# Macaron transformer block with top-k sparse paged attention, convolution and FFNs

A Trainium2 kernel in Tile, and a series of changes to it. Each change is traced through the code, then its result is given.

The kernel runs 32 sample and 512 prompt tokens, held transposed in `self.x` as eight chunks of 128 features by 544 columns, through a gated feed-forward layer, a mixer of top-k sparse attention and short convolution, and a second feed-forward layer. Weights are streamed by `nc.sync.dma_start` into three rotating tags of `WB` = 3 slots each. TensorE accumulates each product over its chunks in PSUM units, with `strips` splitting the 128 output partitions into `CT` column strips. VectorE and ScalarE empty the units, and GpSimd does the power for the norms and the cache gathers. Data dependences and slot releases order the engines, and `keep_in_program_order` additionally holds chosen instructions in the order in which the code writes them.

## The inputs

The reference program's inputs, by name, type and shape:

~~~text
x_prompt: float32 [1, 512, 1024]
x_sample: float32 [8, 4, 1024]
cache_k: float32 [1, 320, 128, 2, 64]
cache_v: float32 [1, 320, 128, 2, 64]
cache_idx_k: float32 [1, 320, 128, 64]
cache_conv: float32 [1, 8, 2, 512]
page_table: int32 [8, 32]
ffn1_norm: float32 [1, 1024]
ffn1_w_gate: float32 [1, 1024, 2816]
ffn1_w_up: float32 [1, 1024, 2816]
ffn1_w_down: float32 [1, 2816, 1024]
mix_norm: float32 [1, 1024]
w_in: float32 [1, 1024, 2888]
conv_w: float32 [1, 3, 512]
conv_b: float32 [1, 512]
q_norm: float32 [1, 64]
k_norm: float32 [1, 64]
w_out: float32 [1, 1024, 1024]
ffn2_norm: float32 [1, 1024]
ffn2_w_gate: float32 [1, 1024, 2816]
ffn2_w_up: float32 [1, 1024, 2816]
ffn2_w_down: float32 [1, 2816, 1024]
~~~

## The kernel

This version passes the check below. Parts that the changes do not touch are left out, as marked.

~~~python
import heapq
from contextlib import ExitStack
import numpy as np
import concourse.bass as bass
from concourse import mybir
F32 = mybir.dt.float32
BF16 = mybir.dt.bfloat16
F16 = mybir.dt.float16
I32 = mybir.dt.int32
I16 = mybir.dt.int16
U16 = mybir.dt.uint16
AF = mybir.ActivationFunctionType
ALU = mybir.AluOpType
AX = mybir.AxisListType
PSUM = bass.MemoryType.PSUM
D, DFF, NS, NP = 1024, 2816, 32, 512
T = NS + NP
HT = T // 2
HALVES = ((0, HT), (HT, T))
TILES = ((0, NS + 256), (NS + 256, T))
KC = D // 128
EPS = 1e-6
BLOCKS = [(0, 8), (8, 16), (16, 22)]
BIG = 1e30
FILL = -1.5e38
TAKEN = -3.0e38
K_P, K_S = 128, 256
NSEG, NEXT = 1024, 32
SCW = NSEG + NEXT
KV = 4
F1 = 0.8
F2 = 3.6
DEEP = 2
WARM = (28, 8, 4, 0)
FIRST = 5000
SQ = ''
GN = ''
SADD = 1
YRP = 0
NQB = 4
PWP = ()
WB = 3
CT = 4
CW = 128 // CT
NKB = 3
KS = [3, 3, 2]
GROUPS = (0, 1, 2, 5, 3)
START = 13
RATIO = 1.5
ON_ACT = ('qT', 'qiT', 'qbi', 'kiT')
ROPE = 'qkij'
PINNED = 'BQK'
LGD = 2
KTB = 3
PSC = 1
LAG = {'e': 1500, 'A': 5000, 'B': 250, 'S': -1000, 'I': 500, 'Q': -500, 'K': 1500, 'L': 0, 'D': 0, 'V': 500, 'P': 500, 's': -500, 'c': 3000, 'w': 500}
PLAN = {'e': (20, 2), 'A': (60, 0.26), 'S': (0, 0.51), 'Q': (11, 0.87), 'K': (48, 3.36), 'L': (61, 0.99), 'B': (40, 0.43), 'I': (129, 4.87), 'V': (35, 0.22), 'D': (170, 2.24), 'c': (188, 23.23)}
PLAN2 = {'s': (0, 14.75), 'c': (16, 8.66), 'D': (47, 0.11), 'P': (44, 7.25), 'w': (135, 10.89)}
C_Q, C_K, C_QI, C_KI = 1536, 2048, 2304, 2816
IDX_SCALE = float(np.float32(64 ** -0.5 * 8 ** -0.5))
def host_consts():
# ... lines 62 to 86 left out
    c["main"] = np.concatenate([np.eye(128), cs, tri, np.tile(np.eye(NS), (4, 1)), valid, vfill, oneh, pat, search, (p % 4)[:, None]], axis=1).astype(np.float32)
# ... lines 88 to 105 left out
_C = host_consts()
NMAIN = _C["main"].shape[1]
class Trunk:
    def __init__(self, tc, ins, outs):
        self.tc, self.nc, self.i, self.o = tc, tc.nc, ins, outs
        self.pin = False
        self.held = []
        self.streams = {}
        self.slot = 0
        self.busy = self.running = None
        self.done = set()
    def mm(self, *args, **kw):
        ins = self.nc.tensor.matmul(*args, **kw)
        return self.tc.keep_in_program_order(ins) if self.pin else ins
    def tp(self, *args):
        ins = self.nc.tensor.transpose(*args)
        return self.tc.keep_in_program_order(ins) if self.pin else ins
    def wunit(self, name):
        return self.ps.tile([128, 2, 512], F32, name=name, tag="w", bufs=2)
    def sunit(self, name):
        return self.ps.tile([128, 512], F32, name=name, tag="s", bufs=1)
    def funit(self, name):
        return self.ps.tile([128, 512], F32, name=name, tag="f", bufs=2)
    def tunit(self, name):
        return self.ps.tile([128, 512], F32, name=name, tag="t", bufs=1)
    def copy(self, key, out, in_):
        if key in ON_ACT:
            self.nc.scalar.activation(out, in_, AF.Copy)
        else:
            self.nc.vector.tensor_copy(out, in_)
    def stream(self, srcs, n, m, slot=None):
        if slot is None:
            slot, self.slot = self.slot, (self.slot + 1) % 3
        st = self.sp.tile([128, n * m], F32, name="wst", tag=f"wst{slot}", bufs=WB)
        stv = st.rearrange("p (a b) -> p a b", a=n)
        for dst, src in srcs(stv):
            self.nc.sync.dma_start(dst, src)
        return stv
    def cols(self, w, c0, m, k0=0, nk=KC, slot=None):
        wv = w.rearrange("(k p) n -> p k n", p=128)
        def srcs(stv):
            return [(stv, wv[:, k0:k0 + nk, c0:c0 + m])]
        return self.stream(srcs, nk, m, slot)
    def strips(self, out, w, act, start, stop, pin=None):
        for j in range(0, 128, CW):
            ins = self.nc.tensor.matmul(out[j:j + CW], w[:, j:j + CW], act, start=start, stop=stop)
            if pin or pin is None and self.pin:
                self.tc.keep_in_program_order(ins)
    def wmm(self, unit, w, act, cuts=HALVES, which=(0, 1)):
        n = w.shape[1]
        for k in range(n):
            for i in which:
                c0, c1 = cuts[i]
                self.strips(unit[:, i, :c1 - c0], w[:, k, :], act[:, k, c0:c1], k == 0, k == n - 1, False)
    def fmm(self, name, w, act):
        for c0, c1 in HALVES:
            u = self.funit(name)
            for k, a in enumerate(act):
                self.strips(u[:, :HT], w[:, k, :], a[:, c0:c1], k == 0, k == len(act) - 1)
            yield slice(c0, c1), u[:, :HT]
    def scaled(self, c, gcol, cols=slice(0, T)):
        if c % 2:
            return self.nc.vector.tensor_scalar(self.xa[:, c, cols], self.x[:, c, cols], gcol, None, op0=ALU.mult)
        return self.nc.scalar.activation(self.xa[:, c, cols], self.x[:, c, cols], AF.Copy, scale=gcol)
    def new_act(self):
        self.xa = self.xp.tile([128, KC, T], F32, name="xa", tag="xa", bufs=1)
    def chunks(self):
        return [self.xa[:, k, :] for k in range(KC)]
    def sumsq(self, c, cs=slice(0, T)):
        nc = self.nc
        if c == 0:
            self.S = self.sm.tile([128, T], F32, name="S", tag="S", bufs=1)
            nc.scalar.activation(self.S, self.x[:, c, :], AF.Square)
        else:
            if cs.start == 0:
                self.sq = self.sm.tile([128, T], F32, name="sq", tag="sq", bufs=1)
            nc.scalar.activation(self.sq[:, cs], self.x[:, c, cs], AF.Square)
            if SADD or c < KC - 1:
                nc.vector.tensor_add(self.S[:, cs], self.S[:, cs], self.sq[:, cs])
    def ntile(self, i):
        return (0, NS) if i == 0 else (NS + 128 * (i - 1), 128)
    def rms(self, ssq):
        nc = self.nc
        ms = self.sm.tile([128, 5], F32, name="ms", tag="ms", bufs=2)
        nc.vector.memset(ms, 1.0)
        nc.scalar.activation(ms[:NS, 0:1], ssq[:NS, 0:1], AF.Copy, scale=1.0 / D, bias=EPS)
        nc.scalar.activation(ms[:, 1:5], ssq[:, 1:5], AF.Copy, scale=1.0 / D, bias=EPS)
        self.rn = self.sm.tile([128, 5], F32, name="rn", tag="rn", bufs=2)
        nc.gpsimd.tensor_tensor(self.rn, ms, self.mhalf.to_broadcast([128, 5]), op=ALU.pow)
    def rms_from_S(self):
        u = self.sunit("ssq")
        for i in range(5):
            c0, n = self.ntile(i)
            if SADD:
                self.nc.tensor.matmul(u[:n, i:i + 1], self.S[:, c0:c0 + n], self.ones, start=True, stop=True)
            else:
                self.nc.tensor.matmul(u[:n, i:i + 1], self.S[:, c0:c0 + n], self.ones, start=True, stop=False)
                self.nc.tensor.matmul(u[:n, i:i + 1], self.sq[:, c0:c0 + n], self.ones, start=False, stop=True)
        self.rms(u)
    def spread(self):
        nc = self.nc
        u, v = self.sunit("rb"), self.tunit("rb0")
        for i in range(5):
            r, c0, n = (v, 0, NS) if i == 0 else (u, 128 * (i - 1), 128)
            nc.tensor.transpose(r[:, c0:c0 + n], self.rn[:n, i:i + 1].to_broadcast([n, 128]), self.ident[:n, :n])
        self.R = self.sm.tile([128, T], F32, name="R", tag="R", bufs=1)
        nc.vector.tensor_copy(self.R[:, NS:], u)
        nc.scalar.activation(self.R[:, :NS], v[:, :NS], AF.Copy)
    def ffn(self, wg, wu, wd, done, late=False):
        nc = self.nc
        wdv = wd.rearrange("(f p) n -> p f n", p=128)
        def hidden(f, G, U):
            t, s, u = (fp.tile([128, T], F32, name=n, tag=n, bufs=2) for n in ("t", "ts", "u"))
            def scale(dst, src):
                if isinstance(src, list):
                    for cs, p in src:
                        nc.vector.tensor_mul(dst[:, cs], p, self.R[:, cs])
                else:
                    nc.vector.tensor_mul(dst.rearrange("p (a b) -> p a b", a=2), src[:, :, :HT], self.R.rearrange("p (a b) -> p a b", a=2))
# ... lines 225 to 228 left out
        with self.tc.tile_pool(name="ffn", bufs=1) as fp:
            for f0, f1 in BLOCKS:
                nf = f1 - f0
                h = fp.tile([128, 8, T], F32, name="h", tag="h", bufs=1)
                for f in range(f0, f1):
                    if f == 0 and not late:
                        first = self.begin_units()
                        continue
                    gp = self.cols(wg, f * 128, 128)
                    if f == 1:
                        self.spread()
                        G = list(self.fmm("G", gp, self.chunks()))
                        hidden(0, *first)
                    else:
                        G = self.wunit("G")
                        self.wmm(G, gp, self.xa)
                    if f == 0:
                        self.rms_from_S()
                    U = self.wunit("U")
                    self.wmm(U, self.cols(wu, f * 128, 128), self.xa)
                    if f == 0:
                        first = G, U
                    else:
                        hidden(f, G, U)
                    if f == 2 and not late:
                        self.begin_rest()
                end = f1 == BLOCKS[-1][1]
                for c in range(KC):
                    parts = self.stream(lambda stv: [(stv, wdv[:, f0:f1, c * 128:(c + 1) * 128])], nf, 128)
                    if end and c == KC - 1:
                        for i, (c0, c1) in enumerate(TILES):
                            Y = self.wunit("Y")
                            self.wmm(Y, parts, h, TILES, (i,))
                            if late and i == 0:
                                done(c - 1)
                            xc = self.x[:, c, c0:c1]
                            nc.vector.scalar_tensor_tensor(xc, Y[:, i, :c1 - c0], 0.5, xc, op0=ALU.mult, op1=ALU.add)
                            done(c, i)
                    else:
                        Y = self.wunit("Y")
                        self.wmm(Y, parts, h)
                        if end and late and c:
                            done(c - 1)
                        xc = self.x[:, c, :].rearrange("p (a b) -> p a b", a=2)
                        nc.vector.scalar_tensor_tensor(xc, Y[:, :, :HT], 0.5, xc, op0=ALU.mult, op1=ALU.add)
                        if end and not late:
                            done(c)
    def begin(self):
        nc, tc, i = self.nc, self.tc, self.i
        cp = self.cp
        main = cp.tile([128, NMAIN], F32, name="main")
# ... lines 280 to 294 left out
        self.ones = cp.tile([128, 1], F32, name="ones")
        nc.vector.memset(self.ones, 1.0)
        self.mhalf = cp.tile([128, 1], F32, name="mhalf")
        nc.vector.memset(self.mhalf, -0.5)
        warm = cp.tile([128, 1], F32, name="warm")
        nc.scalar.activation(warm, self.mhalf, AF.Silu)
        self.par = cp.tile([128, 40], F32, name="par")
        self.x = cp.tile([128, KC, T], F32, name="x")
        self.new_act()
    def begin_units(self):
        nc, tc, i = self.nc, self.tc, self.i
        with tc.tile_pool(name="init", bufs=1) as ip, tc.high_priority(offset=FIRST):
            zero = ip.tile([128, 128], BF16, name="zero")
            nc.vector.memset(zero, 0.0)
            pn = ip.tile([8, 128], F32, name="pn")
            ssq = self.sm.tile([128, 5], F32, name="ssq0", tag="ssq0", bufs=1)
            xn = [ip.tile([128, D], F32, name=f"xn{t}") for t in range(5)]
            flips = {}
            pin = self.tc.keep_in_program_order
            def load(t):
                n = NS if t == 0 else 128
                src = i["x_sample"].rearrange("b t d -> (b t) d") if t == 0 else i["x_prompt"][0, 128 * (t - 1):128 * t, :]
                pin(nc.sync.dma_start(xn[t][:n], src))
            def weights(w, n):
                slot, self.slot = self.slot, (self.slot + 1) % 3
                st = self.sp.tile([128, KC, 128], F32, name="wst", tag=f"wst{slot}", bufs=WB)
                wv = w[0].rearrange("(k p) n -> p k n", p=128)
                def run(k0, k1):
                    pin(nc.sync.dma_start(st[:, k0:k1], wv[:, k0:k1, 0:128]))
                    return st
                return [lambda a=a: run(a * KC // n, (a + 1) * KC // n) for a in range(n)]
            def flip(t):
                _, n = self.ntile(t)
                for h in range(2):
                    flips[t, h] = (self.funit("xT") if t != 1 else self.wunit("xT")[:, 0]).rearrange("p (a b) -> p a b", a=4)
                    for c in range(4):
                        pin(nc.tensor.transpose(flips[t, h][:, c, :n], xn[t][:n, (4 * h + c) * 128:(4 * h + c + 1) * 128], self.ident[:n, :n]))
            def turn(t, act=()):
                c0, n = self.ntile(t)
                for h in range(2):
                    dst, src = self.x[:, 4 * h:4 * h + 4, c0:c0 + n], flips[t, h][:, :, :n]
                    if h in act:
                        pin(nc.scalar.activation(dst, src, AF.Copy))
                    else:
                        pin(nc.vector.tensor_copy(dst, src))
            def squares(t):
                junk = ip.tile([128, D], F32, name="junk", tag="junk", bufs=1)
                _, n = self.ntile(t)
                pin(nc.scalar.activation(junk[:n], xn[t][:n], AF.Square, accum_out=ssq[:n, t:t + 1]))
            def parts(hf, c0, c1):
                for c in range(c0, c1):
                    pin(self.scaled(c, self.par[:, c:c + 1], slice(*TILES[hf])))
            pin(nc.sync.dma_start(pn, i["ffn1_norm"].rearrange("o (k p) -> (o k) p", p=128)))
            load(0)
            load(1)
# ... lines 350 to 356 left out
            def warm(n):
                for _ in range(n):
                    pin(nc.tensor.matmul(junk_ps[:, :128], zero, zero, start=True, stop=True))
            def mms(unit, w, hf):
                c0, c1 = TILES[hf]
                for k in range(KC):
                    self.strips(unit[:, hf, :c1 - c0], w[:, k, :], self.xa[:, k, c0:c1], k == 0, k == KC - 1, True)
            warm(WARM[0])
            u = self.sunit("parT")
            pin(nc.tensor.transpose(u[:, :8], pn, self.ident[:8, :8]))
            pin(nc.vector.tensor_copy(self.par[:, :8], u[:, :8]))
            flip(0)
            turn(0)
# ... lines 370 to 381 left out
            G, U = self.wunit("G"), self.wunit("U")
# ... lines 383 to 392 left out
            self.rms(ssq)
        return [[(slice(c0, c1), u[:, n, :c1 - c0]) for n, (c0, c1) in enumerate(TILES)] for u in (G, U)]
    def begin_rest(self):
        nc, i, cp = self.nc, self.i, self.cp
        def load(dst, src):
            self.tc.keep_in_program_order(nc.gpsimd.dma_start(dst, src))
        load(self.main[:, 128:], i["c_main"][:, 128:])
        pn = self.sm.tile([32, 128], F32, name="pn2", tag="sq", bufs=1)
# ... lines 401 to 404 left out
        u = self.sunit("parT")
        nc.tensor.transpose(u[:, :32], pn, self.ident[:32, :32])
        nc.vector.tensor_copy(self.par[:, 8:], u[:, :32])
        pt = cp.tile([128, 8], I32, name="ptab")
        for r in range(4):
            load(pt[r::4, :], i["page_table"].rearrange("b n -> n b"))
        self.gq = cp.tile([128, 64], F32, name="gq")
        self.gk = cp.tile([128, 64], F32, name="gk")
        load(self.gq, i["q_norm"].to_broadcast([128, 64]))
        load(self.gk, i["k_norm"].to_broadcast([128, 64]))
        self.ii = cp.tile([128, 2, 8], I32, name="ii")
        self.ik = cp.tile([128, 4, 8], I32, name="ik")
        base = cp.tile([128, 8], F32, name="pbase")
# ... lines 418 to 422 left out
    def nat(self, i, wparts, m):
        c0, rows = self.ntile(i)
        u = self.funit("nat")
        n = 0
        for w in wparts:
            for k in range(w.shape[1]):
                if i:
                    self.strips(u[:, :m], self.xa[:, n, c0:c0 + rows], w[:, k, :], n == 0, n == KC - 1)
# ... lines 431 to 433 left out
                else:
                    j = 32 * (n % 4)
                    self.mm(u[j:j + 32, :m], self.xa[:, n, :NS], w[:, k, :], start=n < 4, stop=n >= KC - 4)
                    n += 1
                    if n in (2, 4):
# ... lines 439 to 442 left out
        for c, tag in ((0, "nq"), (256, "nk")):
            w = min(m - c, 256)
            if w > 0:
                t = self.np_.tile([128, 4 if c == 0 else 2, 64], F32, name="part", tag=tag, bufs=NQB if c == 0 else NKB).rearrange("p a b -> p (a b)")
                self.nc.scalar.activation(t[:, :w], u[:, c:c + w], AF.Copy)
                self.mm(v[:NS, c:c + w], self.fold, t[:, :w], start=True, stop=True)
        return v
    def rope(self, v, i, n, nh, kind):
        nc = self.nc
        cs = self.cs
        t1 = self.np_.tile([128, 4, 16], F32, name="rp1", tag="rp1", bufs=2)
        t2 = self.np_.tile([128, 4, 16], F32, name="rp2", tag="rp2", bufs=2)
        def bc(a, b):
            return cs[:n, i, a:b][:, None, :].to_broadcast([n, nh, b - a])
# ... lines 457 to 461 left out
    def qknorm(self, v, n, nh, gain, kind):
        nc = self.nc
        sq = self.np_.tile([128, 4, 64], F32, name="qsq", tag="qsq", bufs=1)
# ... lines 465 to 468 left out
        ms = self.np_.tile([128, 4], F32, name="qms", tag="qms", bufs=2)
        nc.vector.tensor_reduce(ms[:n, :nh], sq[:n, :nh], axis=AX.X, op=ALU.add)
        nc.vector.tensor_scalar(ms[:n, :nh], ms[:n, :nh], 1.0 / 64, EPS, op0=ALU.mult, op1=ALU.add)
        rs = self.np_.tile([128, 4], F32, name="qrs", tag="qrs", bufs=2)
# ... lines 473 to 479 left out
    def load_half(self, pieces, m, ks=(4, 4), slots=(0, 1)):
        wv = self.i["w_in"][0].rearrange("(k p) n -> p k n", p=128)
        parts, k0 = [], 0
        for n in ks:
            parts.append(self.stream(lambda stv: [(stv[:, :, a:a + w], wv[:, k0:k0 + n, c:c + w]) for a, c, w in pieces], n, m, slots[len(parts)]))
            k0 += n
        return parts
    def later(self, f, depth):
        if f:
            self.held.append(f)
        while len(self.held) > depth:
            self.held.pop(0)()
    def idx_group(self, g, i, parts, depth=0):
# ... lines 493 to 497 left out
        q = self.np_.tile([128, 4, 64], F32, name="nq", tag="nq", bufs=NQB)
# ... lines 499 to 504 left out
            def turn():
                w = self.sunit("qiS")
                for h in range(4):
                    self.tp(w[:, h * 32:(h + 1) * 32], dup[:, h].rearrange("p a b -> p (a b)"), self.ident[:NS, :NS])
                for rr in range(2):
                    self.copy("qbi", self.qbi[64 * rr:64 * rr + 64, :, rr, :, 4 * g:4 * g + 4],
                                          w[64 * rr:64 * rr + 64, :128].rearrange("p (h b t) -> p b t h", h=4, b=8))
        else:
            def turn():
                w = self.sunit("qiT")
                for a in range(2):
                    self.tp(w[:, a * 128:(a + 1) * 128], q[:, 2 * a:2 * a + 2].rearrange("p a b -> p (a b)"), self.ident)
                self.copy("qiT", self.qiT[:, 2 * g:2 * g + 2, c0 - NS:c0 - NS + 128], w[:, :256].rearrange("p (a b) -> p a b", a=2))
        self.later(turn, depth + g)
        if g:
            k = self.np_.tile([128, 2, 64], F32, name="nk", tag="nk", bufs=NKB)
# ... lines 521 to 526 left out
            def turn_keys():
                w = self.sunit("kiT")
                self.tp(w[:, :n], k[:n].rearrange("p a b -> p (a b)"), self.ident[:n, :n])
                if i == 0:
                    self.copy("kix", self.kix[:64, :], w[:64, :n])
                else:
                    self.copy("kiT", self.kiT[:, c0 - NS:c0 - NS + 128], w[:, :n])
            self.later(turn_keys, depth + g)
    def qkv_group(self, g, i, parts, depth=0):
# ... lines 536 to 540 left out
        q = self.np_.tile([128, 4, 64], F32, name="nq", tag="nq", bufs=NQB)
# ... lines 542 to 546 left out
            def turn():
                w = self.sunit("qT")
                for a in range(2):
                    self.tp(w[:, a * 128:a * 128 + n], q[:n, 2 * a:2 * a + 2].rearrange("p a b -> p (a b)"), self.ident[:n, :n])
                self.copy("qT", self.qT[:, 2 * g:2 * g + 2, c0:c0 + n], w[:, :256].rearrange("p (a b) -> p a b", a=2)[:, :, :n])
# ... lines 552 to 564 left out
            def turn():
                w = self.sunit("kT")
                self.tp(w[:, :n], kf, self.ident[:n, :n])
                self.copy("kT", self.kT[:, c0:c0 + n], w[:, :n])
        self.later(turn, depth)
    def gather(self, pool, cache, width, idx, name, tag, bufs):
        t = pool.tile([128, width], F32, name=name, tag=tag, bufs=bufs)
        flat = cache.rearrange("o n p h d -> (o n p h d)") if len(cache.shape) == 5 else cache.rearrange("o n p d -> (o n p d)")
        rows = flat.rearrange("(r w) -> r w", w=width)
        self.nc.gpsimd.indirect_dma_start(out=t, out_offset=None, in_=rows,
                                          in_offset=bass.IndirectOffsetOnAxis(ap=idx, axis=0))
        return t
    def key_transpose(self, kn, name):
        w = self.wunit("KTp")
        wf = w.rearrange("p a b -> p (a b)")
        for r in range(8):
            self.tp(wf[:, r * 128:(r + 1) * 128], kn[:, r * 128:(r + 1) * 128], self.ident)
        kt = self.ktp.tile([128, 1024], F32, name=name, tag="KT", bufs=KTB)
        self.nc.scalar.activation(kt, wf, AF.Copy)
        return kt
    def sample_scores(self, mp):
        nc = self.nc
        selb = mp.tile([128, 512], F32, name="selb", tag="flip", bufs=1)
        nc.gpsimd.tensor_copy(selb[:, 0:1], self.rn[:, 0:1])
        nc.scalar.dma_start(selb, self.i["c_late"])
        wm = mp.tile([128, 4, 2, 32], F32, name="wm")
        def head_weights():
            u = self.sunit("wsel")
            for bp in range(4):
                self.mm(u[:, bp * 8:(bp + 1) * 8], selb[:NS, bp * 128:(bp + 1) * 128], self.wi[:NS, 0, :],
                        start=True, stop=True)
            wt = mp.tile([128, 4, 8], F32, name="wt")
            nc.vector.tensor_mul(wt, u[:, :32].rearrange("p (a b) -> p a b", a=4), self.oneh[:, None, :].to_broadcast([128, 4, 8]))
            wc = mp.tile([128, 4], F32, name="wc")
# ... lines 599 to 603 left out
        def headsum(out, S, bp, jh):
            self.mm(out, wm[:, bp, jh, :], S, start=True, stop=True)
        sc = self.sc
        kts, SS = {}, {}
        def keys(n, b2):
            jh, bp = divmod(n, 4)
            b = 2 * bp + b2
            kn = self.gather(self.kvp, self.i["cache_idx_k"], 1024, self.ii[:, jh, b:b + 1], "kn", "kv", KV)
            kts[n, b2] = self.key_transpose(kn, "kt")
        def scores(n):
            bp = n % 4
            w = self.wunit("ssc")
            for hf in range(2):
                for b2 in range(2):
                    self.mm(w[64 * b2:64 * b2 + 64, hf, :], self.qbi[:, 2 * bp + b2].rearrange("p r t h -> p (r t h)"),
                            kts[n, b2][:, hf * 512:(hf + 1) * 512], start=True, stop=True)
            S = self.lgt(n % 4, "Srel")
            nc.scalar.activation(S, w.rearrange("p a b -> p (a b)"), AF.Relu)
# ... lines 622 to 651 left out
        sx = mp.tile([128, 4, NEXT], F32, name="sx")
        u = self.wunit("sxp")[:, 0, :]
        for bp in range(4):
            for b2 in range(2):
                self.mm(u[64 * b2:64 * b2 + 64, bp * NEXT:(bp + 1) * NEXT],
                                 self.qbi[:, 2 * bp + b2].rearrange("p r t h -> p (r t h)"), self.kix, start=True, stop=True)
        nc.scalar.activation(sx, u[:, :4 * NEXT].rearrange("p (a b) -> p a b", a=4), AF.Relu)
        u = self.wunit("sxh")[:, 0, :]
# ... lines 660 to 667 left out
    def sample_select(self, mp):
        nc = self.nc
        V = nc.vector
        sc = self.sc
        flip = mp.tile([128, SCW], I32, name="flip", tag="flip", bufs=1)
# ... lines 673 to 675 left out
        top = mp.tile([128, SCW], I16, name="top", tag="top", bufs=1)
        low = mp.tile([128, SCW], U16, name="low")
# ... lines 678 to 681 left out
        cnt = mp.tile([128, 32], F32, name="cnt")
        V.memset(cnt, 0.0)
        def search(src, bits, base0):
            base = mp.tile([128, 1], F32, name="base", tag="base", bufs=3)
            V.memset(base, base0)
            cand = mp.tile([128, 3], F32, name="cand", tag="cand", bufs=2)
            V.scalar_tensor_tensor(cand, self.sgn, base, self.offs[:, bits // 2 - 1], op0=ALU.mult, op1=ALU.add)
            for b in range(bits // 2 - 1, -1, -1):
# ... lines 690 to 692 left out
                row = mp.tile([128, 32], F32, name="row", tag="row", bufs=2)
                V.transpose(row, cnt)
                if b:
                    nxt = mp.tile([128, 3], F32, name="nxt", tag="nxt", bufs=2)
                    V.scalar_tensor_tensor(nxt, self.sgn, base, self.offs[:, b - 1], op0=ALU.mult, op1=ALU.add)
                tot = mp.tile([128, 8], F32, name="tot", tag="tot", bufs=2)
                V.tensor_reduce(tot, row.rearrange("p (q g) -> p g q", q=4), axis=AX.X, op=ALU.add)
                step = mp.tile([128, 4, 8], F32, name="step", tag="step", bufs=2)
                V.tensor_scalar(step, tot[:, None, :].to_broadcast([128, 4, 8]), self.need, 4.0 ** b, op0=ALU.is_ge, op1=ALU.mult)
                col = mp.tile([128, 32], F32, name="col", tag="col", bufs=2)
                V.transpose(col, step.rearrange("p a b -> p (a b)"))
                add = mp.tile([128, 1], F32, name="add", tag="add", bufs=2)
                V.tensor_reduce(add, col[:, 0:3], axis=AX.X, op=ALU.add)
                if b:
                    cand = mp.tile([128, 3], F32, name="cand", tag="cand", bufs=2)
                    V.scalar_tensor_tensor(cand, self.sgn, add, nxt, op0=ALU.mult, op1=ALU.add)
                old, base = base, mp.tile([128, 1], F32, name="base", tag="base", bufs=3)
# ... lines 710 to 712 left out
        H = yield from search(top, 16, -32768.0)
# ... lines 714 to 716 left out
        pos = mp.tile([128, SCW], I16, name="pos", tag="top", bufs=1)
        nc.scalar.dma_start(pos, self.i["c_pos"])
        L = yield from search(low, 16, 0.0)
        hl = mp.tile([128, 2], I32, name="hl")
# ... lines 721 to 725 left out
        thr = mp.tile([128, 1], F32, name="thr")
# ... lines 727 to 730 left out
        X = yield from search(low, 14, 0.0)
        V.tensor_scalar(self.bias, low, X, -BIG, op0=ALU.is_lt, op1=ALU.mult)
    def nat_idx(self, g):
        parts = self.load_half(*self.idx_cols[g])
        self.busy = self.running
        for t in range(1, 5):
            yield from self.idx_group(g, t, parts, DEEP)
            if t == 4:
                self.busy = None
            yield
# ... lines 741 to 752 left out
    def flush(self):
        while self.held:
            self.later(None, len(self.held) - 1)
            yield
    def sample_queries(self):
        for g in range(2):
            self.nc.vector.tensor_copy(self.qbd[64 * g:64 * g + 64, :, g].rearrange("p b c t -> p c b t"),
                                       self.qT[64 * g:64 * g + 64, :, :NS].rearrange("p c (b t) -> p c b t", b=8))
    def prompt_scores(self, pool):
        nc = self.nc
        for j in (2, 1, 3):
            N = 128 * (j + 1)
            W = self.pw[j]
            q0 = 128 * j
            for hp in range(4):
                w = self.wunit("isc")
                for s in range(2):
                    self.mm(w[:, s, :N], self.qiT[64 * s:64 * s + 64, hp, q0:q0 + 128], self.kiT[64 * s:64 * s + 64, :N],
                                     start=True, stop=True)
                for s in range(2):
                    t = pool.tile([128, 512], F32, name="rel", tag="rel", bufs=2)[:, :N]
# ... lines 774 to 778 left out
                    elif h in PWP:
                        a = pool.tile([128, 512], F32, name="relp", tag="relp", bufs=1)[:, :N]
# ... lines 781 to 787 left out
    def prompt_select(self, pool, scores):
        nc = self.nc
        for j in (2, 1, 3):
            W = self.pw[j]
            self.until(("scores", j), scores)
            for r in range(K_P // 8):
                m8 = pool.tile([128, 8], F32, name="m8", tag="m8", bufs=2)
# ... lines 795 to 800 left out
    def conv(self, cs, pool, early=False):
# ... lines 802 to 804 left out
        if cs[0] == 0:
            self.cst = pool.tile([128, 4, 18], F32, name="cst")
            self.ccT = pool.tile([128, 4, 8, 2], F32, name="ccTs")
            self.R2 = self.sm.tile([128, T], F32, name="R2", tag="sq", bufs=1)
            nc.gpsimd.tensor_tensor(self.R2, self.R, self.R, op=ALU.mult)
            cc = pool.tile([128, T], F32, name="cc", tag="gc", bufs=1)[:16, :512]
# ... lines 811 to 816 left out
        def product(name, c0, use):
            w = self.cols(w_in, c0, 128, slot=2 if early and self.groups else None)
            for a, b in HALVES:
                u = self.tunit(name) if early else self.funit(name)
                for k in range(KC):
                    self.strips(u[:, :HT], w[:, k, :], self.xa[:, k, a:b], k == 0, k == KC - 1)
                    if early and k in (2, 5):
                        yield
                use(slice(a, b), u[:, :HT])
                if early or a:
                    yield
        for c in cs:
            us = pool.tile([128, 8, 6], F32, name="us", tag="us", bufs=1)
            gc = pool.tile([128, T], F32, name="gc", tag="gc", bufs=1)
# ... lines 831 to 844 left out
            def wj(j):
                return par[:, 24 + 4 * j + c:25 + 4 * j + c]
# ... lines 847 to 861 left out
        so = pool.tile([128, T], F32, name="cso", tag="gc", bufs=1)[:18, :512]
# ... lines 863 to 865 left out
    def qk(self, st, q, more):
        nc = self.nc
        kts, w = [], None
        def logits(b4):
            for rr in range(2):
                self.mm(w[32 * b4:32 * b4 + 32, rr, :], self.qbd[:, 4 * st + b4].rearrange("p g c t -> p (g c t)"),
                        kts[b4][:, rr], start=True, stop=not more)
        for b4 in range(4):
            kn = self.gather(self.kvp, self.i["cache_k"], 1024, self.ik[:, q, 4 * st + b4:4 * st + b4 + 1], "ckn", "kv", KV)
            kts.append(self.key_transpose(kn, "KT").rearrange("p (a r b) -> p r a b", r=2, b=128))
            yield
            if b4 >= LGD:
                w = w or self.wunit("lg")
                logits(b4 - LGD)
        for b4 in range(4 - LGD, 4):
            yield
            w = w or self.wunit("lg")
            logits(b4)
        return w
    def qk_bias(self, st, q, w, alone):
        for rr in range(2):
            self.mm(w[:, rr, :], self.sel[:, st, q // 2, rr, :],
                                  self.bias[:, 512 * (q % 2):512 * (q % 2) + 512], start=alone, stop=True)
    def lgt(self, q, name):
        return self.lgp.tile([128, 1024], F32, name=name, tag=f"L{q}", bufs=1)
    def new_logits(self):
        return [self.lgt(q, f"L{q}") for q in range(4)]
    def raw_logits(self, st):
        self.L = {0: self.new_logits()}
        for q in range(4):
            w = yield from self.qk(st, q, False)
            self.nc.scalar.activation(self.L[0][q], w.rearrange("p a b -> p (a b)"), AF.Copy)
    def logits_end(self, st, L, mx, ap):
        nc = self.nc
        Lx = ap.tile([128, NEXT], F32, name="Lx", tag="Lx", bufs=2)
        u = self.wunit("lgx")[:, 0, :]
        for b4 in range(4):
            self.mm(u[32 * b4:32 * b4 + 32, :NEXT], self.qbd[:, 4 * st + b4].rearrange("p g c t -> p (g c t)"),
                             self.kT[:, :NS], start=True, stop=False)
        self.mm(u[:, :NEXT], self.sel[:, st, 0, 0, :], self.bias[:, NSEG:], start=False, stop=True)
        nc.vector.tensor_scalar(Lx, u[:, :NEXT], 0.125, None, op0=ALU.mult, op1=ALU.max, accum_out=mx[:, 4:5])
        nm = ap.tile([128, 1], F32, name="nm", tag="nm", bufs=2)
        nc.vector.tensor_reduce(nm, mx, axis=AX.X, op=ALU.max, negate=True)
        sums = ap.tile([128, 5], F32, name="sums", tag="sums", bufs=2)
        for q in range(4):
            nc.scalar.activation(L[q], L[q], AF.Exp, bias=nm, accum_out=sums[:, q:q + 1])
        nc.scalar.activation(Lx, Lx, AF.Exp, bias=nm, accum_out=sums[:, 4:5])
        rs = ap.tile([128, 1], F32, name="rs", tag="rs", bufs=2)
# ... lines 914 to 916 left out
    def pv_new(self, Lx, O, ap):
# ... lines 918 to 920 left out
        px = ap.tile([NEXT, 128], F32, name="px", tag="px", bufs=1)
        nc.vector.tensor_copy(px, u[:NEXT, 0, :128])
        for b4 in range(4):
            self.mm(O[32 * b4:32 * b4 + 32, :128], px[:, 32 * b4:32 * b4 + 32], self.vn[:NS, 0, :],
                             start=True, stop=False)
    def pv(self, st, q, L, O, ap):
        nc = self.nc
# ... lines 928 to 933 left out
        pt = ap.tile([128, 8, 128], F32, name="PTs", tag="PTs", bufs=1)
        nc.scalar.activation(pt.rearrange("p a b -> p (a b)"), wf, AF.Copy)
        for c in range(8):
            r = 2 * (c % 4) + c // 4
            for b4 in range(4):
                self.mm(O[32 * b4:32 * b4 + 32, :128], pt[:, c, 32 * b4:32 * b4 + 32],
                                 vs[b4][:, r * 128:(r + 1) * 128], start=False, stop=q == 3 and c == 7)
    def pv_end(self, st, O, rs, ap):
        nc = self.nc
        On = ap.tile([128, 128], F32, name="On", tag="On", bufs=1)
# ... lines 944 to 950 left out
    def sample_attend(self, ap):
        nc = self.nc
        L0 = self.L[0]
        mx = [ap.tile([128, 5], F32, name="mx", tag="mx", bufs=2) for _ in range(2)]
# ... lines 955 to 960 left out
        O = self.tunit("O")
# ... lines 962 to 975 left out
        O = self.tunit("O")
# ... lines 977 to 983 left out
    def prompt_softmax(self, j, ch, ap):
        nc = self.nc
        N = 128 * (j + 1)
        q0 = NS + 128 * j
        P = ap.tile([128, 4, 256 if j < 2 else 512], F32, name="P", tag=f"P{j // 2}", bufs=1)
        mx = ap.tile([128, 4], F32, name="pmx", tag="pmx", bufs=2)
# ... lines 990 to 996 left out
        nm = ap.tile([128, 4], F32, name="pnm", tag="pnm", bufs=2)
        nc.vector.tensor_scalar(nm, mx, -1.0, None, op0=ALU.mult)
        sm = ap.tile([128, 4], F32, name="psm", tag="psm", bufs=2)
# ... lines 1000 to 1008 left out
    def prompt_values(self, j, ch, P, ap):
        nc = self.nc
        q0 = NS + 128 * j
        O = self.sunit("pO")
        for kt in range(j + 1):
# ... lines 1014 to 1016 left out
            pt = ap.tile([128, 512], F32, name="pPTs", tag="pPTs", bufs=2)
# ... lines 1018 to 1022 left out
    def prompt_attend(self, ap, select):
        units = [(0, 0), (2, 0), (0, 1), (2, 1), (1, 0), (3, 0), (1, 1), (3, 1)]
        def softmax(j, ch):
            if j:
                self.until(("select", j), select)
            return self.prompt_softmax(j, ch, ap)
        P = softmax(*units[0])
        yield
        for n, u in enumerate(units):
# ... lines 1032 to 1034 left out
            P = nxt
# ... lines 1036 to 1042 left out
            def srcs(stv):
                if part == 0:
                    return [(stv, wv[0:512, cs].rearrange("(k p) n -> p k n", p=128))]
                return [(stv[64 * g:64 * g + 64], wv[512 + 256 * g:768 + 256 * g, cs].rearrange("(k p) n -> p k n", p=64))
                        for g in range(2)]
# ... lines 1048 to 1051 left out
    def until(self, mark, steps):
        while mark not in self.done:
            next(steps)
# ... lines 1055 to 1069 left out
        def step(name):
            return next(parts[name][0], self) is self
        def finish(name):
            if name in parts:
                for b in parts[name][3]:
                    finish(b)
                while not step(name):
                    pass
# ... lines 1078 to 1091 left out
    def weave(self, main, fill, pace):
        due = 0.0
        for _ in main:
            due += pace
            while due >= 1:
                next(fill, None)
                due -= 1
    def steps(self, order, **parts):
        for c in order:
            if c.isupper():
                for _ in parts.pop(c.lower()):
                    pass
            elif next(parts[c], self) is self:
                raise ValueError(f"no step {c} is left")
        return parts
    def mixer(self):
        nc, tc, i = self.nc, self.tc, self.i
        self.idx_cols = [([(0, C_QI, 256)], 256), ([(0, C_QI + 256, 328)], 328, KS, (2, 0, 1))]
        with tc.tile_pool(name="mid", bufs=1) as mp:
            self.qT = mp.tile([128, 4, T], F32, name="qTs")
            self.kT = mp.tile([128, T], F32, name="kTs")
            self.vn = mp.tile([128, 5, 128], F32, name="vn")
            self.pw = {j: mp.tile([128, 128 * (j + 1)], F32, name=f"pw{j}") for j in range(1, 4)}
            self.pw[0] = self.tri
            self.bias = mp.tile([128, SCW], BF16, name="bias")
            self.qbd = mp.tile([128, 8, 2, 4, 4], F32, name="qbd")
            nc.gpsimd.memset(self.qbd, 0.0)
            with tc.tile_pool(name="ktp", bufs=1) as self.ktp, tc.tile_pool(name="lgt", bufs=1) as self.lgp, \
                    ExitStack() as left, ExitStack() as r1, ExitStack() as r2:
                sp = r1.enter_context(tc.tile_pool(name="sel", bufs=1, side="right"))
                self.np_ = r2.enter_context(tc.tile_pool(name="nat", bufs=1, side="right"))
                sb_es = ExitStack()
                sb = sb_es.enter_context(tc.tile_pool(name="selb", bufs=1))
                self.sc = sp.tile([128, SCW], F32, name="sc")
                self.qiT = sb.tile([128, 4, NP], F32, name="qiTs")
                self.kiT = sb.tile([128, NP], F32, name="kiTs")
                self.wi = sp.tile([128, 5, 8], F32, name="wi")
                self.wis = sp.tile([128, 5, 8], F32, name="wis")
                self.qbi = sp.tile([128, 8, 2, 4, 8], F32, name="qbi")
                self.kix = sp.tile([128, NS], F32, name="kix")
# ... lines 1132 to 1135 left out
                for k in (0, 4):
                    t = self.kvp.tile([128, 4, 256], F32, name="wi0", tag="kv", bufs=KV)
# ... lines 1138 to 1145 left out
                def index():
                    for t in range(1, 5):
                        if t == 2:
                            self.later(None, 2)
                            self.done.add("turned")
                        yield from self.idx_group(1, t, last, 4 if t < 2 else DEEP)
                        yield
                def index_rest():
                    yield from self.nat_idx(0)
                    yield from self.flush()
                    nc.vector.tensor_scalar(self.wis[:, 1:5], self.wi[:, 1:5], IDX_SCALE, None, op0=ALU.mult)
                def queries():
                    yield from self.nat_qkv(0)
                    for n, _ in enumerate(self.nat_qkv(1)):
                        if n == 11:
                            self.sample_queries()
                            self.done.add("asked")
                        yield
                def keys():
                    yield from self.nat_qkv(2)
                    yield from self.flush()
                    r2.close()
                def prompt_scores():
                    yield from self.prompt_scores(sb)
                    sb_es.close()
                    hp = left.enter_context(tc.tile_pool(name="hp", bufs=1))
                    half = hp.tile([128, 1024], F16, name="half")
                    nc.sync.dma_start(half, i["c_half"])
                    self.sel = half.rearrange("p (s a r m) -> p s a r m", s=2, a=2, r=2)
                def early_conv():
                    self.y = [self.sm.tile([128, T], F32, name="yc0", tag="S", bufs=1), mp.tile([128, T], F32, name="yc1")]
                    yield from self.conv((0, 1), mp, True)
                def conv():
                    cv = ExitStack()
                    cvp = cv.enter_context(tc.tile_pool(name="cvp", bufs=1))
                    self.y += [cvp.tile([128, T], F32, name=f"yc{c}") for c in (2, 3)]
                    yield from self.conv((2, 3), mp)
                    left.push(cv.pop_all())
                def scores():
                    self.until("turned", gens["A"])
                    yield from self.sample_scores(sp)
                def logits():
                    self.until("asked", gens["Q"])
                    yield from self.raw_logits(0)
                def select():
                    yield from self.prompt_select(mp, gens["I"])
                def attend():
                    yield from self.prompt_attend(self.pp, gens["D"])
                gens = {}
                for n, g in dict(A=index(), B=index_rest(), S=scores(), I=prompt_scores(), V=self.sample_select(sp), Q=queries(),
                                 K=keys(), L=logits(), P=attend(), D=select(), c=conv(), e=early_conv()).items():
# ... lines 1197 to 1201 left out
                with tc.tile_pool(name="att", bufs=1, side="right") as ap, tc.tile_pool(name="patt", bufs=1, side="right") as self.pp:
# ... lines 1203 to 1208 left out
            def done(c):
                self.sumsq(c)
                self.scaled(c, self.par[:, 16 + c:17 + c])
            for c, _ in enumerate(self.w_out(1)):
                done(c)
    def run(self):
        tc, nc = self.tc, self.nc
        with ExitStack() as es:
            self.late_es = es
            self.cp = es.enter_context(tc.tile_pool(name="cp", bufs=1))
            self.xp = es.enter_context(tc.tile_pool(name="xp", bufs=1))
            self.sm = es.enter_context(tc.tile_pool(name="sm", bufs=1))
            self.sp = es.enter_context(tc.tile_pool(name="sp", bufs=1))
            self.ps = es.enter_context(tc.tile_pool(name="ps", bufs=1, space=PSUM))
            self.begin()
            self.kv_es = ExitStack()
            self.kvp = self.kv_es.enter_context(tc.tile_pool(name="kvp", bufs=1, side="right"))
            i, o = self.i, self.o
            def done1(c, part=None):
                if c == 0:
                    self.new_act()
                cs = slice(0, T) if part is None else slice(*TILES[part])
                self.sumsq(c, cs)
                self.scaled(c, self.par[:, 8 + c:9 + c], cs)
            self.ffn(i["ffn1_w_gate"][0], i["ffn1_w_up"][0], i["ffn1_w_down"][0], done1)
            self.mixer()
            with tc.tile_pool(name="yo", bufs=1) as yp:
                yn = yp.tile([128, 4, D], F32, name="yn")
                ys = yp.tile([NS, D], F32, name="ys")
# ... lines 1238 to 1259 left out
_INS = ["x_prompt", "x_sample", "cache_k", "cache_v", "cache_idx_k", "cache_conv", "page_table",
        "ffn1_norm", "ffn1_w_gate", "ffn1_w_up", "ffn1_w_down", "mix_norm", "w_in", "conv_w", "conv_b",
        "q_norm", "k_norm", "w_out", "ffn2_norm", "ffn2_w_gate", "ffn2_w_up", "ffn2_w_down"]
_OUTS = [("y_prompt", (1, 512, 1024)), ("y_sample", (8, 4, 1024)), ("k_prompt", (1, 1, 512, 2, 64)),
# ... lines 1264 to 1266 left out
def kernel(**inputs):
# ... lines 1268 to 1274 left out
    for n, a in given.items():
        arrays["in_" + n] = a
        ins[n] = nc.dram_tensor("in_" + n, a.shape, mybir.dt.from_np(a.dtype), kind="ExternalInput").ap()
    for n, shape in _OUTS:
        outs[n] = nc.dram_tensor("out_" + n, shape, F32, kind="ExternalOutput").ap()
# ... lines 1280 to 1284 left out
~~~

## The check

Each version is built for the chip and then run in the instruction-level simulator with its race detector on. The run must end, and the outputs must be finite and agree with the reference within bounds. A version can fail by a data race (a PSUM bank conflict among them), a semaphore race, a deadlock, NaN or inf, wrong values, a read of memory that it has not written, or a refusal by the build. The simulator fills memory that was never written with NaN and refuses most reads of bytes that still belong to an earlier tile. Tile gives a tile its slot at its first write; tiles of one tag take their slots in the order in which the code first writes them, while other ready work may be reordered; a deadlock over slots is found when the kernel is built.

## Change 1, to the kernel above

~~~diff
--- before.py
+++ after.py
@@ -40,7 +40,7 @@
 NQB = 4
 PWP = ()
 WB = 3
-CT = 4
+CT = 2
 CW = 128 // CT
 NKB = 3
 KS = [3, 3, 2]
@@ -146,11 +146,9 @@
         def srcs(stv):
             return [(stv, wv[:, k0:k0 + nk, c0:c0 + m])]
         return self.stream(srcs, nk, m, slot)
-    def strips(self, out, w, act, start, stop, pin=None):
-        for j in range(0, 128, CW):
-            ins = self.nc.tensor.matmul(out[j:j + CW], w[:, j:j + CW], act, start=start, stop=stop)
-            if pin or pin is None and self.pin:
-                self.tc.keep_in_program_order(ins)
+    def strips(self, out, w, act, start, stop, free=None):
+        mm = self.mm if free is None else self.nc.tensor.matmul
+        return [mm(out[j:j + CW], w[:, j:j + CW], act, start=start, stop=stop) for j in range(0, 128, CW)]
     def wmm(self, unit, w, act, cuts=HALVES, which=(0, 1)):
         n = w.shape[1]
         for k in range(n):
~~~

The change halves the column strips from four to two and rewrites `strips` so that any `free` other than None selects the plain matmul, including the True from `mms` and False from `wmm`. Two things are to be checked: whether the `mms` matmuls in `begin_units` are scheduled soundly among the pinned instructions around them, and whether each 64-partition strip's `start` clears only its own accumulation group's bits.

`mms` passes True in the sixth position, which is now `free`, and `mm = self.mm if free is None else self.nc.tensor.matmul` picks the plain call, so these matmuls leave the kept chain. They read `self.xa`, written by the kept `self.scaled` calls, and weights written by the kept DMAs of `weights`, and all chunks of one half write the same bank of `G` or `U`. Those dependences order them, and each points from earlier code to later code, as does every kept edge. `G` and `U` fill the two `w` slots; the next `w` tile is the `U` of `f == 1`, first written after `hidden(0, *first)`. No wait points forward, so no circle can form.

`CW` is 64, so the strips write partitions 0–63 and 64–127, which are whole quadrants. The Trainium skill's page "PSUM — Partial Sum Buffer" limits a `start` to the bank and quadrants written. Each half, `unit[:, hf]`, is a 2 KiB bank of its own, so each strip clears only its own group and the seven later chunks add.

Verdict: it passes the check.

Result: the version passed the check.

## Change 2, on top of change 1

~~~diff
--- before.py
+++ after.py
@@ -40,7 +40,7 @@
 NQB = 4
 PWP = ()
 WB = 3
-CT = 2
+CT = 1
 CW = 128 // CT
 NKB = 3
 KS = [3, 3, 2]
@@ -146,15 +146,14 @@
         def srcs(stv):
             return [(stv, wv[:, k0:k0 + nk, c0:c0 + m])]
         return self.stream(srcs, nk, m, slot)
-    def strips(self, out, w, act, start, stop, free=None):
-        mm = self.mm if free is None else self.nc.tensor.matmul
-        return [mm(out[j:j + CW], w[:, j:j + CW], act, start=start, stop=stop) for j in range(0, 128, CW)]
+    def strips(self, out, w, act, start, stop):
+        return [self.mm(out[j:j + CW], w[:, j:j + CW], act, start=start, stop=stop) for j in range(0, 128, CW)]
     def wmm(self, unit, w, act, cuts=HALVES, which=(0, 1)):
         n = w.shape[1]
         for k in range(n):
             for i in which:
                 c0, c1 = cuts[i]
-                self.strips(unit[:, i, :c1 - c0], w[:, k, :], act[:, k, c0:c1], k == 0, k == n - 1, False)
+                self.strips(unit[:, i, :c1 - c0], w[:, k, :], act[:, k, c0:c1], k == 0, k == n - 1)
     def fmm(self, name, w, act):
         for c0, c1 in HALVES:
             u = self.funit(name)
@@ -358,7 +357,8 @@
             def mms(unit, w, hf):
                 c0, c1 = TILES[hf]
                 for k in range(KC):
-                    self.strips(unit[:, hf, :c1 - c0], w[:, k, :], self.xa[:, k, c0:c1], k == 0, k == KC - 1, True)
+                    for ins in self.strips(unit[:, hf, :c1 - c0], w[:, k, :], self.xa[:, k, c0:c1], k == 0, k == KC - 1):
+                        pin(ins)
             warm(WARM[0])
             u = self.sunit("parT")
             pin(nc.tensor.transpose(u[:, :8], pn, self.ident[:8, :8]))
@@ -425,7 +425,7 @@
         for w in wparts:
             for k in range(w.shape[1]):
                 if i:
-                    self.strips(u[:, :m], self.xa[:, n, c0:c0 + rows], w[:, k, :], n == 0, n == KC - 1)
+                    self.mm(u[:, :m], self.xa[:, n, c0:c0 + rows], w[:, k, :], start=n == 0, stop=n == KC - 1)
                     n += 1
                     if n in (3, 6):
                         yield
~~~

The change makes each `strips` call issue one full-width matmul, sends every `strips` call through `self.mm`, pins the matmuls of `mms` from the returned list, and calls `self.mm` directly in `nat`. Two things are to be checked: whether every `wmm` call made while `self.pin` is set can keep program order without a slot deadlock, and whether the `mms` matmuls are ordered consistently with the pinned work in `begin_units`.

`wmm` now reaches `self.mm`, which keeps a matmul only while `self.pin` is set; `__init__` sets it False. While it is set, the kept order is the written order. There, each `G` and `U` from `f == 2` on is followed by `hidden(f, G, U)` before another `w` tile is written. `first` is followed by `hidden(0, *first)` before the `U` of `f == 1`, and each `Y` by its `scalar_tensor_tensor`. Two `w` slots suffice along that order, so no kept matmul waits for a later one.

`CW` is 128, so `range(0, 128, CW)` has one pass and `strips` returns a list of one. `pin(ins)` therefore runs before the next matmul is emitted, and the TensorE chain in `begin_units` is simply the written one: warm matmuls, transposes and `mms` products. Each product reads `self.xa` and weights whose writers stand earlier in the code. A full-width `start` clears four quadrants of one bank, and `unit[:, hf]` has that bank to itself. In `nat`, the direct `self.mm` is the same single matmul.

Verdict: it passes the check.

Result: the version passed the check.

## Change 3, to the kernel above

~~~diff
--- before.py
+++ after.py
@@ -156,7 +156,7 @@
         for k in range(n):
             for i in which:
                 c0, c1 = cuts[i]
-                self.strips(unit[:, i, :c1 - c0], w[:, k, :], act[:, k, c0:c1], k == 0, k == n - 1, False)
+                self.strips(unit[:, i, :c1 - c0], w[:, k, :], act[:, k, c0:c1], k == 0, k == n - 1, True)
     def fmm(self, name, w, act):
         for c0, c1 in HALVES:
             u = self.funit(name)
@@ -427,7 +427,7 @@
         for w in wparts:
             for k in range(w.shape[1]):
                 if i:
-                    self.strips(u[:, :m], self.xa[:, n, c0:c0 + rows], w[:, k, :], n == 0, n == KC - 1)
+                    self.mm(u[:, :m], self.xa[:, n, c0:c0 + rows], w[:, k, :], start=n == 0, stop=n == KC - 1)
                     n += 1
                     if n in (3, 6):
                         yield
~~~

The change passes True as `pin` from `wmm`, so its matmuls are kept in program order, and makes `nat` issue one full-width `self.mm` for prompt tiles. Two things are to be checked: whether pinned `wmm` matmuls in `ffn` can run in written order given the `w` slots and their other pinned neighbours, and whether `nat` keeps the pinning and flags its accumulation needs.

In `strips`, `if pin or pin is None and self.pin` holds for True, so each `wmm` matmul is kept as soon as it is emitted, and the kept order is the written order. In `ffn`, `first` fills the two `w` slots. At `f == 1` the code writes `self.spread()`, then `fmm` into its two `f` units, then `hidden(0, *first)`, and only then the `U` product. That product waits for reads of `first`, which need `self.R` and matmuls written earlier. From `f == 2` on, `hidden(f, G, U)` reads both units before a new `G`, and each `Y` is read by its `scalar_tensor_tensor` before the second `Y` after it. No kept matmul waits for anything written later, so two slots suffice.

In `nat`, `self.mm` keeps its matmul under `self.pin`, the flag that `strips` consulted for `pin=None`. Prompt tiles have 128 rows, so one matmul per chunk covers `u[:, :m]`. `start` holds at `n == 0` alone, `stop` at `n == KC - 1`, and `u` owns its 2 KiB bank, so all eight chunks accumulate.

Verdict: it passes the check.

Result: the version passed the check.
